# A change to a kernel

A Trainium2 kernel in Tile. Each change is traced through the code before it is run; then its result is given, and at the end why.

## The inputs

From the reference program:

~~~python
D_MODEL = 1024
BATCH = 1
SEQ = 256
DEPTH = 1
CHUNK = 64
N_ATTN_HEADS = 8
HEAD_DIM = 64
D_ATTN = N_ATTN_HEADS * HEAD_DIM
D_LRU = D_MODEL - D_ATTN
N_LRU_BLOCKS = 8
LRU_BLOCK = D_LRU // N_LRU_BLOCKS
CONV_WIDTH = 4
LRU_C = 8.0
N_IDX_HEADS = 8
IDX_DIM = 64
TOPK_MAX = 256
Q_BLOCK = 128
NUM_BUCKETS = 32
MAX_DISTANCE = 128
D_FF = 2816
N_MOD = 9
EPS = 1e-6
SPLIT_SIZES = (D_ATTN, D_ATTN, D_ATTN, N_IDX_HEADS * IDX_DIM, IDX_DIM, N_IDX_HEADS, D_LRU, D_LRU)
D_IN = sum(SPLIT_SIZES)
DEPTH_2 = 2
HGRN_WIDTH = D_MODEL // 4
HGRN_HEADS = HGRN_WIDTH // HEAD_DIM
HGRN_KEY_DIM = HEAD_DIM
HGRN_VAL_DIM = HEAD_DIM
HGRN_KEY_WIDTH = HGRN_HEADS * HGRN_KEY_DIM
HGRN_CHUNK = 64
ATTN_WIDTH = 3 * D_MODEL // 8
ATTN_HEADS = ATTN_WIDTH // HEAD_DIM
DILATED_PAIRS = ((128, 1), (512, 4), (2048, 16))
ATTN_BLOCK = 128
MAX_DISTANCE_2 = 2048
SSM_WIDTH = D_MODEL - HGRN_WIDTH - ATTN_WIDTH
SSM_HEADS = SSM_WIDTH // HEAD_DIM
SSM_GROUPS = 2
SSM_STATE = 128
SSM_CONV = 4
def setup_inputs(seed=0):
    out = dict(first_inputs(seed))
    for name, value in second_inputs(seed + 1).items():
        if name != "x":
            out[name + "_2"] = value
    return out
def setup_inputs(seed=0):
    import zlib
    import numpy as np
    out = dict(_drawn_inputs(seed))
    spreads = {}
    factors = {'lru_conv_b': 3.131,
     'lru_b_a': 8.0,
     'lru_b_i': 8.0,
     'hgrn_norm_w_2': 8.0,
     'q_norm_w_2': 8.0,
     'k_norm_w_2': 8.0,
     'rel_bias_2': 5.023,
     'ssm_conv_b_2': 3.081,
     'ssm_d_2': 8.0,
     'ssm_norm_w_2': 3.837,
     'ffn_norm_w_2': 8.0,
     'peer_w_query_2': 3.271,
     'peer_sub_keys_2': 3.271,
     'peer_down_2': 3.576,
     'peer_up_2': 3.219}
    for name, (base, spread) in spreads.items():
        noise = np.random.default_rng([zlib.crc32(name.encode()), seed]).standard_normal(out[name].shape)
        drawn = base * np.exp(spread * noise) if base else spread * noise
        out[name] = jnp.asarray(drawn.astype(out[name].dtype))
    for name, factor in factors.items():
        out[name] = (out[name] * factor).astype(out[name].dtype)
    return out
~~~

## The kernel

This version passes the check below. Parts that the changes do not touch are left out, as marked.

~~~python
import math
import numpy as np
import concourse.bass as bass
import concourse.tile as tile
from concourse import mybir
F32 = mybir.dt.float32
F32R = mybir.dt.float32r
F16 = mybir.dt.float16
I32 = mybir.dt.int32
U32 = mybir.dt.uint32
AF = mybir.ActivationFunctionType
ALU = mybir.AluOpType
# ... lines 13 to 44 left out
def constants():
# ... lines 46 to 48 left out
    after = (i[:, None] > i[None, :]).astype(np.float32)
# ... lines 50 to 68 left out
    for a, half in enumerate((64, 32, 16, 8, 4, 2, 1)):
# ... lines 70 to 82 left out
def layout(inp):
# ... lines 84 to 88 left out
    parts, at = [], 0
    def col(name, a):
# ... lines 91 to 93 left out
        parts.append(a)
        at += a.shape[1]
    col("bada", f["b_ada"][0])
    for n in ("ffn1_pre_g", "ffn1_post_g", "mix_pre_g", "mix_post_g", "ffn2_pre_g", "ffn2_post_g"):
# ... lines 98 to 130 left out
    for a, n in enumerate(("lru_w_a", "lru_w_i")):
# ... lines 132 to 135 left out
    for l in range(2):
# ... lines 137 to 152 left out
        row = np.concatenate([f["ssm_dt_bias_2"][l], f["ssm_a_log_2"][l], np.repeat(f["ssm_d_2"][l], 64),
                              f["ssm_norm_w_2"][l], np.tile(f["hgrn_norm_w_2"][l], 4)])
        o[f"rows{l}"] = row.reshape(1, -1)
    return {k: np.ascontiguousarray(v) for k, v in o.items()}
ROW = {"dtb": (0, 6), "alog": (6, 12), "d": (12, 396), "snorm": (396, 780), "hnorm": (780, 1036)}
def program(tc, I, out, dbg=None, stop=None):
    nc = tc.nc
    V, S, T, G = nc.vector, nc.scalar, nc.tensor, nc.gpsimd
# ... lines 161 to 163 left out
    cst = es.enter_context(tc.tile_pool(name="cst", bufs=1))
    ring = es.enter_context(tc.tile_pool(name="ring", bufs=4))
    tiny = es.enter_context(tc.tile_pool(name="tiny", bufs=4))
    mm = es.enter_context(tc.tile_pool(name="mm", bufs=4, space=PSUM))
    acc = es.enter_context(tc.tile_pool(name="acc", bufs=2, space=PSUM))
    dram = es.enter_context(tc.tile_pool(name="dram", bufs=1, space=bass.MemoryType.DRAM))
    def bank(name="b"):
        return mm.tile([128, 512], F32, name="mm", tag="mm")
    x = cst.tile([128, 2, 1024], F32, name="x")
    for tb in range(2):
# ... lines 174 to 179 left out
    ident, upto, after = (cpk[:, 128 * i:128 * i + 128] for i in range(3))
# ... lines 181 to 192 left out
        raw = ring.tile([128, 1024], F32, name="raw", tag="raw")
        nc.sync.dma_start(raw[:, :n], ap)
        return raw
    def split(raw, n=1024, at=None):
        if at is None:
            hi = ring.tile([128, 1024], F32R, name="whi", tag="whi", bufs=RING)
# ... lines 199 to 201 left out
        S.copy(hi[:, :n], raw[:, :n])
# ... lines 203 to 207 left out
        e.tensor_tensor(lo[:, :n], raw[:, :n], hi[:, :n].bitcast(F32), ALU.subtract)
# ... lines 209 to 211 left out
    def split_act(pool, src, n, name, bufs=1):
        hi = pool.tile([128, n], F32R, name=name + "h", bufs=bufs)
        lo = pool.tile([128, n], F32R, name=name + "l", bufs=bufs)
        S.copy(hi, src)
        V.tensor_tensor(lo, src, hi.bitcast(F32), ALU.subtract)
# ... lines 217 to 225 left out
        S.activation(scr, src, AF.Square, accum_out=ss)
        return ss
    hh = [cst.tile([128, 4, 256], F32R, name=f"hh{i}") for i in range(2)]
    hl = [cst.tile([128, 4, 256], F32R, name=f"hl{i}") for i in range(2)]
    def scoped(name):
        return tc.tile_pool(name=name, bufs=1, reuse_waits="tile")
    def put_parts(ps, tb, g, scale, shift, pool):
        c = slice(tb * 128, tb * 128 + 128)
        hi, lo = hh[g][:, :, c], hl[g][:, :, c]
        if scale is not None:
            h32 = pool.tile([128, 4, 128], F32, name="h32", bufs=3)
            if shift is None:
                V.tensor_tensor(h32, ps, scale[:, 4 * g:4 * g + 4, None].to_broadcast([128, 4, 128]), ALU.mult)
            else:
                for k in range(4):
                    q = 4 * g + k
                    if k < 2:
                        V.tensor_scalar(h32[:, k], ps[:, k], scale[:, q:q + 1], shift[:, q:q + 1], op0=ALU.mult, op1=ALU.add)
                    else:
                        S.activation(h32[:, k], ps[:, k], AF.Identity, bias=shift[:, q:q + 1], scale=scale[:, q:q + 1])
            ps = h32
        S.copy(hi, ps)
        V.tensor_tensor(lo, ps, hi.bitcast(F32), ALU.subtract)
    def norm_tb(tb, scale, shift, pool):
# ... lines 250 to 252 left out
        V.tensor_scalar(dg, ident, r, None, op0=ALU.mult)
        for g in range(2):
            ps = bank().rearrange("p (k n) -> p k n", k=4)
            for k in range(4):
                T.matmul(ps[:, k], x[:, tb, (4 * g + k) * 128:(4 * g + k + 1) * 128], dg, start=True, stop=True)
            put_parts(ps, tb, g, scale, shift, pool)
    def begin(update, scale, shift, values=None, spare=None):
        ws, pss = [], [None, None]
        if values is not None:
            aps, per, n = values
            at = [spare.tile([128, 1024], F32R, name=f"spare{p}") for p in "hl"]
            ws = [weights(ap, per * n) for ap in aps[:3]] + [weights(aps[3], per * n, at)]
        with scoped("norm") as pool:
            for tb in range(2):
                update(tb)
                norm_tb(tb, scale, shift, pool)
                if values is not None:
                    pss[tb] = bank()[:, :n]
                    proj_t1(pss[tb], ws, per, n, tb)
        return pss
    def hT(part, k, lo=0, n=256):
        return (hh if part == 0 else hl)[k // 4][:, k % 4, lo:lo + n]
# ... lines 275 to 280 left out
    def proj_t1(ps, ws, per, n, tb, c0=0):
        for c, w in enumerate(ws):
# ... lines 283 to 288 left out
    def rows_of(ys, parts, tb, held, first, last):
        c = slice(tb * 128, tb * 128 + 128)
        for k, (hi, lo) in held:
            ph, pl = parts(k)
            for p_, w_ in ((ph, hi), (ph, lo), (pl, hi)):
                for h in range(2):
                    w = slice(h * 512, h * 512 + 512)
                    T.matmul(ys[tb][:, h], p_[:, c], w_[:, w], start=k == first and p_ is ph and w_ is hi,
                             stop=k == last and p_ is pl)
    def bank2():
        return acc.tile([128, 2, 512], F32, name="b2", tag="y")
    def acc_pair():
        return [acc.tile([128, 2, 512], F32, name=f"y{tb}", tag="y") for tb in range(2)]
    class Weave:
        def __init__(self):
            self.live = []
        def add(self, *gens):
            self.live += gens
        def step(self, n=1):
            for _ in range(n):
                if self.live:
                    g = self.live.pop(0)
                    if next(g, 1) is None:
                        self.live.append(g)
        def drain(self):
            while self.live:
                self.step()
# ... lines 316 to 325 left out
        raw = load(I["wada"][j, k])
        V.scalar_tensor_tensor(mscr, raw, 1.0, sc, op0=ALU.mult, op1=ALU.mult, accum_out=modp[:, q:q + 1])
# ... lines 328 to 335 left out
    def pace(gen, rate):
        owed = 0.0
        while True:
            owed += rate
            while owed >= 1.0:
                owed -= 1.0
                next(gen, None)
            yield
# ... lines 344 to 347 left out
    def post_row(i, j, g, by, pool):
        V.scalar_tensor_tensor(pst[:, i], mod[:, j * 8:j * 8 + 8], by, colv(g), op0=ALU.mult, op1=ALU.mult)
        row = pool.tile([128, 1024], F32, name="mrow")
        for h in range(2):
            ps = bank()
            dg = pool.tile([128, 512], F32, name="mdiag", bufs=1)
            for k in range(4):
                V.tensor_scalar(dg[:, k * 128:(k + 1) * 128], ident, pst[:, i, 4 * h + k:4 * h + k + 1], None, op0=ALU.mult)
            T.matmul(ps, ones, dg, start=True, stop=True)
            S.copy(row[:, h * 512:(h + 1) * 512], ps)
        return row
    def residual(ys, row, pool):
        def update(tb):
# ... lines 361 to 363 left out
            V.scalar_tensor_tensor(scr, y, r, row, op0=ALU.mult, op1=ALU.mult)
# ... lines 365 to 370 left out
    def ffn(name, pool, scope, extra, row_of, first):
# ... lines 372 to 374 left out
        for f in range(NFF):
            if f < len(first):
                ps = first[f]
            else:
                ps = bank().rearrange("p (a n) -> p a n", a=2)
# ... lines 380 to 386 left out
            S.copy(hdh[:, f], hd)
            V.tensor_tensor(hdl[:, f], hd, hdh[:, f].bitcast(F32), ALU.subtract)
            if f >= len(first):
                next(extra)
                next(extra)
            if f == NFF - 3:
                row = row_of()
# ... lines 394 to 397 left out
        held = []
        for k in range(NFF):
            at = None
            if k >= NFF - TAIL:
                at = [tail.tile([128, 1024], F32R, name=f"tail{k}{p}") for p in "hl"]
            held.append((k, weights(dn[k], at=at)))
            next(extra)
            if at is None:
# ... lines 406 to 408 left out
        for tb in range(2):
            rows_of(ys, parts, tb, held, 0, NFF - 1)
        return ys, row, tail
# ... lines 412 to 415 left out
        V.tensor_scalar(t[1], t[0], 2.0, None, op0=ALU.add)
# ... lines 417 to 419 left out
        V.tensor_scalar(t[2], t[1], 1.0 / 19, None, op0=ALU.mult)
        for k in range(8, 0, -1):
            V.scalar_tensor_tensor(t[2], t[2], 1.0 / (2 * k + 1), t[1], op0=ALU.add, op1=ALU.mult)
        V.scalar_tensor_tensor(t[2], t[2], 1.0, t[0], op0=ALU.add, op1=ALU.mult)
        V.tensor_scalar(t[3], z, 0.0, None, op0=ALU.max)
        V.scalar_tensor_tensor(t[4], t[2], 2.0, t[3], op0=ALU.mult, op1=ALU.add)
        return t[4]
    def bias_rows(name, rel, oh, rows, heads, pool):
        w = pool.tile([rows, heads], F32, name="brel" + name)
        if rows > 32:
            V.memset(w, 1.0)
        nc.scalar.dma_start(w[:32], I[rel])
        o = pool.tile([rows, 512], F32, name="boh" + name)
        nc.scalar.dma_start(o, I[oh])
        ps = bank()
        T.matmul(ps[:heads], w, o, start=True, stop=True)
        r = pool.tile([heads, 384], F32, name="brow" + name)
        S.copy(r, ps[:heads, :384])
        d = dram.tile([heads, 128, 384], F32, name="bd" + name)
        nc.scalar.dma_start(d, r[:, None, :].to_broadcast([heads, 128, 384]))
        return d
    def bias_load(d, heads, pool):
        t = pool.tile([128, heads, 256], F32, name="bias")
        a = d[:]
        G.dma_start(t, bass.AP(tensor=a.tensor, offset=a.offset + 127, ap=[[383, 128], [128 * 384, heads], [1, 256]]))
        return t
    def attend(pool, tb, heads, qT, kT, bias, extra, PTs, rcs):
        nk = (tb + 1) * 128
        off = 256 - nk
        sm = pool.tile([128, heads], F32, name=f"sm{tb}")
        PT = pool.tile([128, heads, nk], F32, name=f"prT{tb}", tag=f"prT{tb}")
        for h0 in range(0, heads // 2, 2):
            n = min(2, heads // 2 - h0)
            pss = bank2().rearrange("p a (i n) -> p a i n", i=2)
            for i in range(n):
                for a in range(2):
                    r = slice(a * 64, a * 64 + 64)
                    T.matmul(pss[:, a, i, :nk], qT[r, h0 + i, tb * 128:tb * 128 + 128], kT[r, h0 + i, :nk], start=True, stop=True)
            L = pool.tile([128, 2, 2, 256], F32, name="lg", bufs=2)
            nm = pool.tile([128, 2, 2], F32, name="nm", bufs=2)
            Lv = L[:, :, :n, :nk]
            V.tensor_tensor(Lv, pss[:, :, :n, :nk], bias[:, 2 * h0:2 * h0 + 2 * n, off:].rearrange("p (i a) n -> p a i n", a=2), ALU.add)
            if extra is not None:
                V.tensor_tensor(Lv, Lv, extra[:, None, None, :nk].to_broadcast([128, 2, n, nk]), ALU.add)
            V.tensor_reduce(nm[:, :, :n], Lv, axis=AX.X, op=ALU.max)
            V.tensor_scalar(nm[:, :, :n], nm[:, :, :n], -1.0, None, op0=ALU.mult)
            for a in range(2):
                for i in range(n):
                    h = 2 * (h0 + i) + a
                    S.activation(L[:, a, i, :nk], L[:, a, i, :nk], AF.Exp, bias=nm[:, a, i:i + 1], accum_out=sm[:, h:h + 1])
            yield
            for a in range(2):
                pt = bank().rearrange("p (i n) -> p i n", i=2)
                for i in range(n):
                    for sb in range(tb + 1):
                        c = slice(sb * 128, sb * 128 + 128)
                        T.transpose(pt[:, i, c], L[:, a, i, c], ident)
                S.copy(PT[:, 2 * h0 + a:2 * h0 + a + 2 * n - 1:2], pt[:, :n, :nk])
            yield
        rc = pool.tile([128, heads], F32, name=f"rc{tb}")
        V.reciprocal(rc, sm)
        PTs[tb], rcs[tb] = PT, rc
    def attend_v(tb, heads, PT, rc, v, o_sb):
        po = bank()
        for h in range(heads):
            for sb in range(tb + 1):
                T.matmul(po[:, h * 64:h * 64 + 64], PT[:, h, sb * 128:sb * 128 + 128], v[:, sb, h * 64:h * 64 + 64],
                         start=sb == 0, stop=sb == tb)
        V.tensor_tensor(o_sb.rearrange("p (h d) -> p h d", h=heads), po[:, :heads * 64].rearrange("p (h d) -> p h d", h=heads),
                        rc[:, :, None].to_broadcast([128, heads, 64]), ALU.mult)
    def rsqrt(pool, a, rows, w, name):
        y = pool.tile([rows, w], F32, name=name + "y")
        u = pool.tile([rows, w], F32, name=name + "u")
        yi, ui = y.bitcast(I32), u.bitcast(I32)
        V.tensor_scalar(ui, a.bitcast(I32), 1, None, op0=ALU.arith_shift_right)
        V.tensor_scalar(yi, ui, -1.0, float(0x5f3759df), op0=ALU.mult, op1=ALU.add)
        for _ in range(3):
# ... lines 497 to 500 left out
    def first_tiles(pool):
        with scoped("first") as p2:
            xT = p2.tile([128, 8, 256], F32, name="xT")
            for tb in range(2):
# ... lines 505 to 508 left out
                for g in range(2):
                    ps = bank().rearrange("p (k n) -> p k n", k=4)
                    for k in range(4):
                        T.matmul(ps[:, k], x[:, tb, (4 * g + k) * 128:(4 * g + k + 1) * 128], dg, start=True, stop=True)
                    S.copy(xT[:, 4 * g:4 * g + 4, tb * 128:tb * 128 + 128], ps)
            banks = [bank().rearrange("p (a n) -> p a n", a=2) for _ in range(4)]
            for _ in range(2):
                b2 = bank2()
                banks += [b2[:, u].rearrange("p (a n) -> p a n", a=2) for u in range(2)]
            for k in range(8):
                mod_col(1, k)
                mod_col(0, k)
                c = slice(k, k + 1)
                V.tensor_tensor(mod[:, 8 + k:9 + k], modp[:, 8 + k:9 + k], colv("bada")[:, 8 + k:9 + k], ALU.add)
                V.scalar_tensor_tensor(scl[:, 0, c], mod[:, 8 + k:9 + k], 1.0, colv("ffn1_pre_g")[:, c], op0=ALU.add, op1=ALU.mult)
                V.tensor_tensor(mod[:, c], modp[:, c], colv("bada")[:, c], ALU.add)
                h32 = p2.tile([128, 256], F32, name="h32", bufs=2)
                V.tensor_scalar(h32, xT[:, k], scl[:, 0, c], mod[:, c], op0=ALU.mult, op1=ALU.add)
                S.copy(hT(0, k), h32)
                V.tensor_tensor(hT(1, k), h32, hT(0, k).bitcast(F32), ALU.subtract)
                for u in range(2):
                    hi, lo = (v.rearrange("p (f a m) -> p f a m", a=2, m=128) for v in weights(I["ffn1_k"][k, u]))
                    for f in range(NEARLY // 2):
                        for a in range(2):
                            ps = banks[u * (NEARLY // 2) + f][:, a]
                            T.matmul(ps, hi[:, f, a], hT(0, k), start=k == 0 and a == 0, stop=False)
                            T.matmul(ps, hi[:, f, a], hT(1, k), start=False, stop=False)
                            T.matmul(ps, lo[:, f, a], hT(0, k), start=False, stop=k == 7 and a == 1)
            return banks
    def run_ffn(name, i, j0, js, post_g, nxt):
        with tc.tile_pool(name=name, bufs=1, reuse_waits="tile") as pool:
            first = first_tiles(pool) if name == "ffn1" else []
            more = mods_of(js)
            scope = ExitStack()
            ys, row, tail = ffn(name, pool, scope, pace(more, max(len(js) * 8.0 / 46, 0.25)), lambda: post_row(i, j0 + 2, post_g, 0.5, pool), first)
            for _ in more:
                pass
# ... lines 546 to 557 stand in the diff
            w.step(step)
    def begin_mix1(update, pool):
        pre_scale(1, 4, "mix_pre_g")
        return begin(update, scl[:, 1], mod[:, 24:32], ([I["win_v"][c] for c in range(4)], 2, 512), pool)
    def begin_ffn2(update, pool):
        pre_scale(2, 7, "ffn2_pre_g")
        begin(update, scl[:, 2], mod[:, 48:56])
    share[0] = SHARE_FFN1
    pv = run_ffn("ffn1", 0, 0, [2, 3, 4, 5], "ffn1_post_g", begin_mix1)
    say("x1", x)
    if stop == "x1":
        es0.close()
        es.close()
        return
    with tc.tile_pool(name="pre", bufs=1) as pre:
        bt1 = bias_rows("a", "rel1", "oh1", 32, 8, pre)
        bt2 = bias_rows("b", "rel2", "oh2", 33, 6, pre)
    def mixer1(pool, pv, nxt):
        v = pool.tile([128, 2, 512], F32, name="v")
        for tb in range(2):
            S.copy(v[:, tb], pv[tb])
# ... lines 579 to 585 stand in the diff
        xp = pool.tile([128, 4, 259], F32, name="xp")
        gl = pool.tile([128, 4, 256], F32, name="gl")
        G.memset(xp[:, :, 0:3], 0.0)
# ... lines 589 to 604 stand in the diff
            sp = softplus(pool, nlam, 4, "spl")
            sp8 = pool.tile([128, 2, 4], F32, name="sp8")
            V.tensor_scalar(sp8[:, 0], sp, -8.0, None, op0=ALU.mult)
            V.tensor_scalar(sp8[:, 1], sp, 4.0, None, op0=ALU.mult)
            yield
            for t in range(4):
                S.activation(xc[:, t], xp[:, t, 0:256], AF.Identity, bias=colv("lru_conv_b")[:, t:t + 1], scale=colv("lconv0")[:, t:t + 1])
                for j in range(1, 4):
                    V.scalar_tensor_tensor(xc[:, t], xp[:, t, j:j + 256], colv(f"lconv{j}")[:, t:t + 1], xc[:, t],
                                           op0=ALU.mult, op1=ALU.add)
                yield
            for t in range(4):
                ps = bank().rearrange("p (a n) -> p a n", a=2)
                for a in range(2):
                    T.matmul(ps[:, a], bd[:, a, t], xc[:, t], start=True, stop=True)
                S.activation(gr[:, t], ps[:, 0], AF.Sigmoid, bias=colv("lru_b_a")[:, t:t + 1])
                S.activation(gi[:, t], ps[:, 1], AF.Sigmoid, bias=colv("lru_b_i")[:, t:t + 1])
                V.tensor_tensor(gi[:, t], gi[:, t], xc[:, t], ALU.mult)
                if t % 2:
                    yield
            th = pool.tile([128, 4, 256], F32, name="th", tag="qi")
            for t in range(4):
                S.activation(th[:, t], gr[:, t], AF.Tanh, scale=sp8[:, 1, t:t + 1])
            for t in range(4):
                S.activation(gr[:, t], gr[:, t], AF.Exp, scale=sp8[:, 0, t:t + 1])
            S.activation(th, th, AF.Sqrt)
            yield
            for t in range(4):
                V.scalar_tensor_tensor(th[:, t], gr[:, t], 1.0, th[:, t], op0=ALU.add, op1=ALU.mult)
# ... lines 634 to 640 stand in the diff
            yield
            ps = bank()
            for t in range(4):
                T.matmul(ps[:, :256], ones, xc[:, t], start=t == 0, stop=t == 3)
            lr = pool.tile([128, 256], F32, name="lr")
            V.tensor_scalar(lr, ps[:, :256], 1.0 / 512, EPS, op0=ALU.mult, op1=ALU.add)
# ... lines 647 to 655 stand in the diff
                nk = (tb + 1) * 128
                for h0 in (0, 2):
                    pss = bank2().rearrange("p a (i n) -> p a i n", i=2)
                    for i in range(2):
                        for e in range(2):
                            r = slice(e * 64, e * 64 + 64)
                            T.matmul(pss[:, e, i, :nk], qi[r, h0 + i, tb * 128:tb * 128 + 128], ki[r, :nk], start=True, stop=True)
                    rlt = pool.tile([128, 2, 2, 256], F32, name="rl", tag="lg", bufs=2)
                    S.activation(rlt[:, :, :, :nk], pss[:, :, :, :nk], AF.Relu)
                    a = am[tb]
                    for e in range(2):
                        for i in range(2):
                            h = 2 * (h0 + i) + e
                            g = wT[:, tb, h:h + 1]
                            if h == 0:
                                V.tensor_scalar(a[:, :nk], rlt[:, e, i, :nk], g, None, op0=ALU.mult)
                            else:
                                V.scalar_tensor_tensor(a[:, :nk], rlt[:, e, i, :nk], g, a[:, :nk], op0=ALU.mult, op1=ALU.add)
                    yield
            for tb in range(2):
                nk = (tb + 1) * 128
                a = am[tb]
                V.memset(a[0:64, nk - 64:nk], FILL)
                m8 = pool.tile([128, 8], F32, name="m8", bufs=2)
                for u in range(8):
                    V.max(m8, a[:, :nk])
                    V.match_replace(a[:, :nk], m8, a[:, :nk], TAKEN)
# ... lines 683 to 712 stand in the diff
            yield
            scr = pool.tile([128, 512], F16, name="atscr", bufs=2)
            r = rstd_of(sumsq(o, 512, scr), 512)
            dg = pool.tile([128, 128], F32, name="adg", bufs=2)
            V.tensor_scalar(dg, ident, r, None, op0=ALU.mult)
            yield
            ps = bank().rearrange("p (k n) -> p k n", k=4)
            for kk in range(4):
                T.matmul(ps[:, kk], o[:, kk * 128:(kk + 1) * 128], dg, start=True, stop=True)
# ... lines 722 to 736 stand in the diff
            rows_of(ys, parts, tb, held, 4, 3)
        nxt(residual(ys, row, pool), pool)
    share[0] = SHARE_MIX1
    with tc.tile_pool(name="mix1", bufs=1, reuse_waits="tile") as pool:
        mixer1(pool, pv, begin_ffn2)
    say("x2", x)
    if stop == "x2":
        es0.close()
        es.close()
        return
    def begin_mix2(l):
        def go(update, pool):
            return begin(update, colv(f"attn_norm{l}"), None, ([I[f"win2_t{l}0"][c] for c in range(4)], 2, 512), pool)
        return go
    share[0] = 0.0
    pv = run_ffn("ffn2", 2, 6, [8], "ffn2_post_g", begin_mix2(0))
    es0.close()
    say("x3", x)
    if stop == "x3":
        es.close()
        return
    def mixer2(l, pool, pv, nxt):
        tk = pool.tile([128, 2, 1280], F32, name="tk")
        hv, hg, av, sz = tk[:, :, 0:256], tk[:, :, 256:512], tk[:, :, 512:896], tk[:, :, 896:1280]
        for tb in range(2):
            S.copy(hv[:, tb], pv[tb][:, 0:256])
            S.activation(hg[:, tb], pv[tb][:, 256:512], AF.Silu)
        bias2 = bias_load(bt2, 6, pool)
        lev = pool.tile([128, 8, 128], I32, name="lev")
        G.dma_start(lev.rearrange("p a n -> p (a n)"), I["lev"].rearrange("p a n -> p (a n)"))
        sel = pool.tile([12, 6, 128], F32, name="sel")
# ... lines 768 to 770 left out
        def row(n):
# ... lines 772 to 774 left out
        hq = pool.tile([128, 2, 256], F32, name="hq")
        fg = pool.tile([128, 2, 256], F32, name="fg")
        aq = pool.tile([128, 3, 256], F32, name="aq")
        ak = pool.tile([128, 3, 256], F32, name="ak")
# ... lines 779 to 786 left out
        def tokens(c, n, step, put):
            pss = [bank()[:, :n] for _ in range(2)]
            for i in range(4):
                ws = [weights(I[f"win2_t{l}{c}"][i], 2 * n)]
                for tb in range(2):
                    proj_t1(pss[tb], ws, 2, n, tb, i)
                if i < 3:
                    w.step(step)
            for tb in range(2):
                put(tb, pss[tb])
            w.step(step)
        halves = (64, 32, 16, 8, 4, 2, 1, 0, 128)
        def level_z(half):
            if half == 0:
                return hq, hk
            Z = pool.tile([128, 2, 256], F32, name="Z", bufs=3)
            if half == 128:
                for t in range(2):
                    V.tensor_scalar(Z[:, t, 0:128], b[:, t, 0:128], b[:, t, 127:128], -1.0, op0=ALU.subtract, op1=ALU.mult)
# ... lines 806 to 808 left out
                V.tensor_tensor(Z[:, :, 128:256], Z[:, :, 128:256], hq[:, :, 128:256], ALU.mult)
            else:
# ... lines 811 to 815 left out
                V.tensor_tensor(zb[:, :, 0], mid, bb[:, :, 0], ALU.subtract)
                V.tensor_tensor(zb[:, :, 1], bb[:, :, 1], mid, ALU.subtract)
                S.activation(Z, Z, AF.Exp)
                V.tensor_tensor(zb[:, :, 0], zb[:, :, 0], view(hk)[:, :, 0], ALU.mult)
                V.tensor_tensor(zb[:, :, 1], zb[:, :, 1], view(hq)[:, :, 1], ALU.mult)
            return Z, Z
        def level_a(a, half, qs, ks):
            pss = bank2().rearrange("p a (b t n) -> p a b t n", b=2, t=2)
            for t in range(2):
                for tb in range(1 if half == 128 else 2):
                    cs = slice(tb * 128, tb * 128 + 128)
                    cq = slice(128, 256) if half == 128 else cs
                    for p in range(2):
                        r = slice(p * 64, p * 64 + 64)
                        T.matmul(pss[:, p, tb, t], ks[r, t, cs], qs[r, t, cq], start=True, stop=True)
            if half == 128:
                S.copy(A[:, :, 2], pss[:, :, 0])
            else:
                V.copy_predicated(A[:, :, 0:2].rearrange("p a b t n -> p a (b t) n"),
                                  lev[:, None, a:a + 1].to_broadcast([128, 2, 4, 128]),
                                  pss.rearrange("p a b t n -> p a (b t) n"))
        def hgrn():
            if l == 1:
                e = [pool.tile([128, 2], F32, name=f"lb{i}") for i in range(5)]
                V.tensor_tensor(e[2], colv("hlb0"), colv("hlb1"), ALU.max)
                for i in range(2):
                    V.tensor_tensor(e[i], colv(f"hlb{i}"), e[2], ALU.subtract)
# ... lines 843 to 848 left out
                V.tensor_tensor(e[3], e[3], e[0], ALU.subtract)
                V.tensor_scalar(e[4], e[3], -1.0, 1.0, op0=ALU.mult, op1=ALU.add)
                for t in range(2):
                    V.tensor_scalar(fg[:, t], fg[:, t], e[4][:, t:t + 1], e[3][:, t:t + 1], op0=ALU.mult, op1=ALU.add)
            V.tensor_scalar(hk, fg, -1.0, 1.0, op0=ALU.mult, op1=ALU.add)
            S.activation(fg, fg, AF.Ln)
            for t in range(2):
                for tb in range(2):
                    c = slice(tb * 128, tb * 128 + 128)
                    V.tensor_tensor_scan(b[:, t, c], ones, fg[:, t, c], 0.0, ALU.mult, ALU.add)
# ... lines 859 to 861 left out
            for a, half in enumerate(halves):
# ... lines 863 to 866 left out
            for tb in range(2):
                ps = bank()
# ... lines 869 to 875 left out
                S.copy(o, ps[:, :256])
# ... lines 877 to 882 left out
                V.tensor_tensor(o, o, row("hnorm"), ALU.mult)
                V.tensor_tensor(mix[tb][:, 0:256], o, hg[:, tb], ALU.mult)
                yield
        PT, rc = [None, None], [None, None]
        def dilated():
            ps = bank()
            sq = pool.tile([128, 6, 256], F32, name="sq", tag="prT1")
            for i, s in enumerate((aq, ak)):
# ... lines 891 to 901 left out
            for i in range(0, 6, 2):
                ps = bank()
                for u in range(2):
                    s = (aq if i + u < 3 else ak)[:, (i + u) % 3]
# ... lines 906 to 909 left out
            w.add(attend(pool, 0, 6, aq, ak, bias2, None, PT, rc), attend(pool, 1, 6, aq, ak, bias2, None, PT, rc))
# ... lines 911 to 913 left out
        py = []
        def mamba():
            dt = softplus(pool, zt.rearrange("p a h -> p (a h)"), 12, "spd").rearrange("p (a h) -> p a h", a=2)
            na = pool.tile([128, 6], F32, name="na")
            S.activation(na, row("alog"), AF.Exp)
# ... lines 919 to 923 left out
            for h in range(7):
                prev = la
                if h < 6:
                    la = []
                    for tb in range(2):
                        t = pool.tile([128, 128], F32, name=f"la{tb}", bufs=2)
                        V.tensor_scalar(t, after, dta[:, tb, h:h + 1], None, op0=ALU.mult)
                        la.append(t)
                if h > 0:
                    ps = bank()
# ... lines 934 to 939 left out
                    Ws.append(W)
# ... lines 941 to 944 left out
            for g in range(2):
                ps = bank()
# ... lines 947 to 950 left out
                S.copy(t[:, 1], ps[:, 128:256])
                V.tensor_tensor(t[:, 2], ps[:, 256:384], upto, ALU.mult)
                bc.append(t)
                yield
            for tb in range(2):
                ps = bank()
                for t in range(3):
                    T.transpose(ps[:, t * 128:t * 128 + 128], xc[:, t, tb * 128:tb * 128 + 128], ident)
                S.copy(xt[:, tb], ps[:, :384])
                V.tensor_tensor(yd[tb], xt[:, tb], row("d"), ALU.mult)
                yield
            py.extend(bank() for _ in range(2))
# ... lines 963 to 975 left out
        def mamba_end(tb):
# ... lines 977 to 981 left out
            for g in range(2):
                S.activation(s2[:, g * 192:g * 192 + 192], y[:, g * 192:g * 192 + 192], AF.Square, accum_out=ss[:, g:g + 1])
            r = rstd_of(ss, 192, 2)
            for g in range(2):
                c = slice(g * 192, g * 192 + 192)
                V.scalar_tensor_tensor(mix[tb][:, 640 + g * 192:832 + g * 192], y[:, c], r[:, g:g + 1], row("snorm")[:, c],
                                       op0=ALU.mult, op1=ALU.mult)
        def put_mix(tb, k0, n):
            ps = bank().rearrange("p (k n) -> p k n", k=4)
            for k in range(n):
                T.transpose(ps[:, k], mix[tb][:, (k0 + k) * 128:(k0 + k + 1) * 128], ident)
            c = slice(tb * 128, tb * 128 + 128)
            for g in range(2):
                lo, hi = max(k0, 4 * g), min(k0 + n, 4 * g + 4)
                if lo < hi:
                    p, u = ps[:, lo - k0:hi - k0], slice(lo - 4 * g, hi - 4 * g)
                    S.copy(hh[g][:, u, c], p)
                    V.tensor_tensor(hl[g][:, u, c], p, hh[g][:, u, c].bitcast(F32), ALU.subtract)
        def conv(t):
            S.activation(xc[:, t], xb[:, t, 0:256], AF.Identity, bias=colv(f"sconvb{l}")[:, t:t + 1], scale=colv(f"sconv{l}0")[:, t:t + 1])
            for j in range(1, 4):
                V.scalar_tensor_tensor(xc[:, t], xb[:, t, j:j + 256], colv(f"sconv{l}{j}")[:, t:t + 1], xc[:, t],
                                       op0=ALU.mult, op1=ALU.add)
        def convs():
            for t in range(7):
                while t >= len(ready):
                    yield
                conv(t)
                yield
            S.activation(xc, xc, AF.Silu)
# ... lines 1012 to 1022 stand in the diff
            S.copy(av[:, tb], ps[:, 0:384])
        tokens(1, 390, 2, put_av)
        w.add(convs(), mamba())
# ... lines 1026 to 1032 stand in the diff
                yield
            attend_v(0, 6, PT[0], rc[0], av, mix[0][:, 256:640])
            while PT[1] is None:
                yield
            attend_v(1, 6, PT[1], rc[1], av, mix[1][:, 256:640])
        w.add(values())
        while PT[1] is None or len(w.live) > 1:
            w.step()
        for tb in range(2):
            put_mix(tb, 0, 2)
            put_mix(tb, 2, 3)
        ys = acc_pair()
        def parts(k):
            return hT(0, k), hT(1, k)
        for k in range(5):
            held = [(k, weights(I[f"wout2_{l}"][k]))]
            for tb in range(2):
                rows_of(ys, parts, tb, held, 0, 7)
                w.step(2)
        w.drain()
        held = [(k, weights(I[f"wout2_{l}"][k])) for k in range(5, 8)]
        for tb in range(2):
            mamba_end(tb)
        for tb in range(2):
            put_mix(tb, 5, 3)
            rows_of(ys, parts, tb, held, 0, 7)
        say(f"mix{l}a", mix[0])
        say(f"mix{l}b", mix[1])
        nxt(plain(ys), pool)
    def topk_steps(l, pool, keep):
        qT = pool.tile([128, 8, 256], F32, name="qT")
        sk = pool.tile([128, 256], F32, name="sk")
        G.dma_start(sk, I[f"skeys{l}"])
        for hp in range(4):
            ps = bank().rearrange("p (a n) -> p a n", a=2)
# ... lines 1068 to 1070 left out
            S.copy(qT[:, 2 * hp:2 * hp + 2], ps)
# ... lines 1072 to 1075 left out
        for tb in range(2):
            sv = pool.tile([128, 8, 2, 16], F32, name="sv", bufs=2)
            si = pool.tile([128, 8, 2, 16], U32, name="si", bufs=2)
            for hp in range(4):
                ps = bank()
                for a in range(2):
                    T.matmul(ps[:, a * 256:a * 256 + 256], qT[:, 2 * hp + a, tb * 128:tb * 128 + 128], sk, start=True, stop=True)
                s = pool.tile([128, 4, 128], F32, name="s", bufs=3)
                S.copy(s.rearrange("p a n -> p (a n)"), ps)
# ... lines 1085 to 1117 left out
            for h in range(8):
                for kk in range(16):
                    scr = pool.tile([128, 50], F32, name="cscr", bufs=2)
                    V.scalar_tensor_tensor(scr, iota[:, 0:50], pf[:, h, kk:kk + 1], code[:, h], op0=ALU.is_equal, op1=ALU.mult,
                                           accum_out=ch[:, h * 16 + kk:h * 16 + kk + 1])
                    if kk % 8 == 7:
                        yield
            g = pool.tile([128, 8, 16], F32, name="gate", bufs=2)
            V.tensor_tensor(g, top, top[:, :, 0:1].to_broadcast([128, 8, 16]), ALU.subtract)
# ... lines 1127 to 1131 left out
            ps = bank()
# ... lines 1133 to 1143 left out
            V.tensor_tensor(gT[:, 1, c], gT[:, 0, c], g16, ALU.subtract)
            V.tensor_copy(gT[:, 0, c], g16)
            yield
    def peer(l, nxt):
        with ExitStack() as st:
# ... lines 1149 to 1158 left out
            next(steps)
# ... lines 1160 to 1162 left out
            def gates():
                for t0 in range(0, 256, 4):
                    ps = bank().rearrange("p (t n) -> p t n", t=4)
# ... lines 1166 to 1174 left out
                    for u in range(2):
# ... lines 1176 to 1180 left out
                        if m < half:
                            S.activation(store[u][:, m:, t0:t0 + 4], ps[:, :, u * half + m:(u + 1) * half].rearrange("p t n -> p n t"),
                                         AF.Copy, scale=1.0 / GATE_SCALE)
# ... lines 1184 to 1188 left out
            for n in range(0, 128, 2):
                ps = bank().rearrange("p (a n) -> p a n", a=2)
# ... lines 1191 to 1202 left out
                if picking:
                    for _ in range(TOPK_STEP):
                        if next(steps, 1) is not None:
# ... lines 1206 to 1215 left out
                else:
                    paid += groups
                    while paid >= 1.0:
                        paid -= 1.0
                        next(gs, 1)
            for _ in gs:
                pass
# ... lines 1223 to 1227 left out
            parts = [[c0.tile([128, 2, 256], F32R, name=f"c{p}") for p in "hl"], [hh[0], hl[0]], [hh[1], hl[1]]]
# ... lines 1229 to 1231 left out
            for i, (n, m) in enumerate(groups):
                if n == 0:
                    cp.close()
                    p2.close()
                    tail = st.enter_context(tc.tile_pool(name="uptail", bufs=1, reuse_waits="tile"))
                last = i == len(groups) - 1
                if last:
                    ch, cl = (tail.tile([128, 4, 256], F32R, name=f"c{p}") for p in "hl")
# ... lines 1240 to 1243 left out
                S.copy(ch, c)
                V.tensor_tensor(cl, c, ch.bitcast(F32), ALU.subtract)
                for a in range(m):
                    at = [tail.tile([128, 1024], F32R, name=f"tail{a}{p}") for p in "hl"] if last else None
                    held.append(((i, a), weights(I[f"pup{l}"][n + a], at=at)))
# ... lines 1249 to 1256 left out
        for tb in range(2):
# ... lines 1258 to 1291 left out
~~~

## The check

Each version is built for the chip and then run in the instruction-level simulator with its race detector on. The run must end, and the outputs must be finite and agree with the reference within bounds. A version can fail by a data race, a semaphore race, a deadlock, NaN or inf, wrong values, a read of memory that it has not written, or a refusal by the build. The simulator fills memory that was never written with NaN and refuses most reads of bytes that still belong to an earlier tile. Tile gives a tile its slot at its first write; tiles of one tag take their slots in the order in which the code first writes them, while other ready work may be reordered; a deadlock over slots is found when the kernel is built.

## Change 1, to the kernel above

~~~diff
--- before.py
+++ after.py
@@ -546,12 +546,14 @@
             got = nxt(residual(ys, row, tail), tail)
             scope.close()
             return got
-    def tiles_f(ap, t, w, step, put):
+    def tiles_f(ap, t, w, tick, put, step=1):
         for a in range(0, len(t), 2):
             ps = bank().rearrange("p (a n) -> p a n", a=2)
             m = min(2, len(t) - a)
             for b in range(m):
                 proj_f(ps[:, b], [v.rearrange("p (k m) -> p k m", k=8) for v in weights(ap[t[a + b]])])
+                if tick is not None:
+                    next(tick)
                 if b < m - 1:
                     w.step(step)
             put(a, m, ps[:, :m])
@@ -579,7 +581,7 @@
         bias1 = bias_load(bt1, 8, pool)
         bd = pool.tile([128, 2, 4, 128], F32, name="lrubd")
         G.dma_start(bd.rearrange("p a b m -> p (a b m)"), I["lru_bd"])
-        qi = pool.tile([128, 4, 256], F32, name="qi")
+        qi = pool.tile([128, 4, 256], F32, name="qi", tag="qi")
         ki = pool.tile([128, 256], F32, name="ki")
         q = pool.tile([128, 4, 256], F32, name="q")
         k = pool.tile([128, 4, 256], F32, name="k")
@@ -589,16 +591,14 @@
         wT = pool.tile([128, 2, 8], F32, name="wT")
         lru = pool.tile([128, 4, 256], F32, name="lru")
         xc = pool.tile([128, 4, 256], F32, name="xc")
-        gr = pool.tile([128, 4, 256], F32, name="gr")
-        gi = pool.tile([128, 4, 256], F32, name="gi")
+        gr = pool.tile([128, 4, 256], F32, name="gr", tag="gr")
+        gi = pool.tile([128, 4, 256], F32, name="gi", tag="gi")
+        lp = []
         am = [pool.tile([128, 256], F32, name=f"sc{tb}") for tb in range(2)]
         w = Weave()
         more = mods_of([6, 7])
         ap = I["win_f"]
         mg = colv("merge_g")
-        def gemv():
-            for _ in more:
-                yield
         def recur():
             nlam = pool.tile([128, 4], F32, name="nlam")
             V.tensor_scalar(nlam, colv("lru_lambda"), -1.0, None, op0=ALU.mult)
@@ -634,7 +634,6 @@
                 V.tensor_tensor(gi[:, t], gi[:, t], th[:, t], ALU.mult)
                 V.tensor_tensor_scan(lru[:, t], gr[:, t], gi[:, t], 0.0, ALU.mult, ALU.add)
                 yield
-        def recur_end():
             S.activation(gl, gl, AF.Gelu_apprx_tanh)
             V.tensor_tensor(lru, lru, gl, ALU.mult)
             S.activation(xc, lru, AF.Square)
@@ -647,9 +646,10 @@
             lr = rsqrt(pool, lr, 128, 256, "lrn")
             for t in range(4):
                 V.scalar_tensor_tensor(lru[:, t], lru[:, t], mg[:, 4 + t:5 + t], lr, op0=ALU.mult, op1=ALU.mult)
-            S.copy(hh[1], lru)
-            V.tensor_tensor(hl[1], lru, hh[1].bitcast(F32), ALU.subtract)
-            yield
+            for u, tag in enumerate(("gr", "gi")):
+                lp.append(pool.tile([128, 4, 256], F32R, name=f"lp{u}", tag=tag))
+            S.copy(lp[0], lru)
+            V.tensor_tensor(lp[1], lru, lp[0].bitcast(F32), ALU.subtract)
         def pick():
             rl = {}
             for tb in range(2):
@@ -683,30 +683,29 @@
                     if u % 2:
                         yield
                 V.tensor_scalar(a[:, :nk], a[:, :nk], TAKEN, OUT, op0=ALU.not_equal, op1=ALU.mult)
-        tiles_f(ap, range(13, 17), w, 1, lambda t, m, ps: S.copy(xp[:, t:t + m, 3:259], ps))
-        w.add(recur())
-        tiles_f(ap, range(0, 4), w, 1, lambda t, m, ps: S.activation(qi[:, t:t + m], ps, AF.Copy, scale=0.125))
-        tiles_f(ap, range(4, 5), w, 1, lambda t, m, ps: S.copy(ki[:, None], ps))
+        PT = [None, None]
+        rc = [None, None]
+        tick = pace(more, 0.6)
+        tiles_f(ap, range(0, 4), w, tick, lambda t, m, ps: S.activation(qi[:, t:t + m], ps, AF.Copy, scale=0.125))
+        tiles_f(ap, range(4, 5), w, tick, lambda t, m, ps: S.copy(ki[:, None], ps))
         ps = bank()
         proj_f(ps[:8, :256], [u[:, :64].rearrange("p (k m) -> p k m", k=8) for u in weights(I["win_w"], 64)])
         wi = pool.tile([8, 256], F32, name="wi")
         S.activation(wi, ps[:8, :256], AF.Copy, scale=8.0 ** -0.5)
-        w.step(1)
+        row = post_row(1, 5, "mix_post_g", 1.0, pool)
         ps = bank()
         for tb in range(2):
             T.transpose(ps[:, tb * 8:tb * 8 + 8], wi[:, tb * 128:tb * 128 + 128], ident[:8, :8])
         S.copy(wT.rearrange("p a b -> p (a b)"), ps[:, :16])
-        w.add(pick(), gemv())
-        tiles_f(ap, range(5, 9), w, 3, lambda t, m, ps: S.activation(q[:, t:t + m], ps, AF.Copy, scale=0.125))
-        tiles_f(ap, range(9, 13), w, 3, lambda t, m, ps: S.copy(k[:, t:t + m], ps))
+        w.add(pick())
+        tiles_f(ap, range(13, 17), w, tick, lambda t, m, ps: S.copy(xp[:, t:t + m, 3:259], ps))
+        w.add(recur())
+        tiles_f(ap, range(17, 21), w, tick, lambda t, m, ps: S.copy(gl[:, t:t + m], ps), 2)
+        tiles_f(ap, range(5, 9), w, tick, lambda t, m, ps: S.activation(q[:, t:t + m], ps, AF.Copy, scale=0.125), 2)
+        tiles_f(ap, range(9, 13), w, tick, lambda t, m, ps: S.copy(k[:, t:t + m], ps), 2)
         w.drain()
-        PT = [None, None]
-        rc = [None, None]
-        row = post_row(1, 5, "mix_post_g", 1.0, pool)
         w.add(attend(pool, 0, 8, q, k, bias1, am[0], PT, rc), attend(pool, 1, 8, q, k, bias1, am[1], PT, rc))
-        tiles_f(ap, range(17, 21), w, 3, lambda t, m, ps: S.copy(gl[:, t:t + m], ps))
-        w.add(recur_end())
-        w.drain()
+        w.step(2)
         def values(tb):
             o = pool.tile([128, 512], F32, name=f"at{tb}")
             attend_v(tb, 8, PT[tb], rc[tb], v, o)
@@ -722,15 +721,20 @@
             put_parts(ps, tb, 0, mg, None, pool)
             yield
         def parts(kk):
+            if kk >= 4:
+                return lp[0][:, kk - 4], lp[1][:, kk - 4]
             return hT(0, kk), hT(1, kk)
         ys = acc_pair()
-        w.add(values(0), values(1))
         for kk in range(4, 8):
             held = [(kk, weights(I["wout"][kk]))]
             for tb in range(2):
                 rows_of(ys, parts, tb, held, 4, 3)
-                w.step(1)
+                w.step(2)
         w.drain()
+        w.add(values(0), values(1))
+        w.drain()
+        for _ in more:
+            pass
         at = [pool.tile([128, 1024], F32R, name=f"last{p}") for p in "hl"]
         held = [(kk, weights(I["wout"][kk], at=at if kk == 3 else None)) for kk in range(4)]
         for tb in range(2):
@@ -1012,11 +1016,11 @@
             ready.append("x")
             yield
         ready = []
-        tiles_f(ap, range(0, 2), w, 0, lambda t, m, ps: S.activation(hq[:, t:t + m], ps, AF.Copy, scale=0.125))
-        tiles_f(ap, range(2, 4), w, 0, lambda t, m, ps: S.activation(fg[:, t:t + m], ps, AF.Sigmoid))
+        tiles_f(ap, range(0, 2), w, None, lambda t, m, ps: S.activation(hq[:, t:t + m], ps, AF.Copy, scale=0.125), 0)
+        tiles_f(ap, range(2, 4), w, None, lambda t, m, ps: S.activation(fg[:, t:t + m], ps, AF.Sigmoid), 0)
         w.add(hgrn())
-        tiles_f(ap, range(4, 7), w, 1, lambda t, m, ps: S.copy(aq[:, t:t + m], ps))
-        tiles_f(ap, range(7, 10), w, 1, lambda t, m, ps: S.copy(ak[:, t:t + m], ps))
+        tiles_f(ap, range(4, 7), w, None, lambda t, m, ps: S.copy(aq[:, t:t + m], ps), 1)
+        tiles_f(ap, range(7, 10), w, None, lambda t, m, ps: S.copy(ak[:, t:t + m], ps), 1)
         w.add(dilated())
         def put_av(tb, ps):
             V.tensor_tensor(zt[:, tb], ps[:, 384:390], row("dtb"), ALU.add)
@@ -1026,7 +1030,7 @@
         def put_xb(t, m, ps):
             S.copy(xb[:, t:t + m, 3:259], ps)
             ready.extend(range(m))
-        tiles_f(ap, range(10, 17), w, 3, put_xb)
+        tiles_f(ap, range(10, 17), w, None, put_xb, 3)
         tokens(2, 384, 3, lambda tb, ps: S.activation(sz[:, tb], ps, AF.Silu))
         def values():
             while PT[0] is None:
~~~

### Trace

1. Hunks in order.
   - `tiles_f` becomes `(ap, t, w, tick, put, step=1)` and calls `next(tick)` after each `proj_f`.
   - `qi`, `gr` and `gi` get explicit tags, and a list `lp` appears. `gemv` goes.
   - `recur_end` is fused into `recur`.
   - The LRU split now goes to two F32R tiles `lp0` and `lp1` on tags "gr" and "gi", instead of `hh[1]`, `hl[1]`.
   - The projection order changes. `post_row(1, 5, ...)` moves up.
   - `gl` is projected after `recur` is added.
   - After the drain both `attend` generators are added, with only `w.step(2)`.
   - `parts` reads `lp` for kk >= 4. The `wout` loop for kk 4..7 steps the weave by 2. `values` come after it. `for _ in more` finishes the mods.
   - Mixer 2 calls pass `None` and explicit steps. Pools touched: `mm` (4 banks), `acc` tag "y" (2 slots of 2 banks), `pool`, `ring`.

2. Call forms. Does each printed call bind correctly? `tiles_f(ap, range(0, 4), w, tick, lambda...)` binds step=1, and `..., 2)` binds step=2. Mixer 2 gives `None`, a lambda, then 0, 1 or 3, with `put_xb, 3` for the last. The guard `if tick is not None` covers `None`. `pace` loops for ever, so `next(tick)` cannot raise StopIteration. The printed calls bind.

3. Mods. There are 4+1+4+4+4+4 = 21 ticks at 0.6, about 12 advances of `more`. The body of `mods_of` is left out. Whatever remains is finished by `for _ in more: pass`, which stands before `nxt(residual(...))`, and that is where `pre_scale(2, 7, ...)` and `mod[:, 48:56]` are read. The early `post_row` reads `mod[:, 40:48]`, j = 5, from the `ffn1` list `[2, 3, 4, 5]`, drained in `run_ffn`. Both sources precede their readers.

4. Does the fused `recur` read `gl` before it is projected? Steps of `recur` before the Gelu: 1 (sp8), 4 (convolutions), 2 (gates, yield at t = 1 and 3), 1 (Sqrt), 4 (scans), so 12 yields, and the Gelu is in step 13. After `w.add(recur())` the live list is [pick, recur]. `tiles_f(17..20)` with step 2: first group 2 steps, put `gl[0:2]`, 2 steps; second group 2 steps, put `gl[2:4]`. By the last put there were 6 steps, 3 of them for `recur`, which has reached convolution t = 1. `gl` is written in full ten steps before its read. `xp` is likewise complete, since `range(13, 17)` comes before the add.

5. Tags "gr" and "gi". `lp0` is first written by `S.copy(lp[0], lru)`. The last reads of `gr` and `gi` are the four scans, earlier in the same generator, and `lru` depends on them. `lp1` goes to "gi" under the same order. Size is 4 KiB per partition for each, equal to the earlier tiles. `w.drain()` before the attends completes `recur`, so `lp` has both entries before `parts(4)` indexes it. `lp[0][:, kk - 4]` has shape [128, 256], sliced `[:, c]` in `rows_of`, as for `hT`. The F32R producers are ACT and DVE writing SBUF, legal operands.

6. Tag "qi". `th` shares the slot of `qi`. `pick` reads `qi` in its first four steps; `tiles_f(13..16)` with step 1 gives exactly 4 steps to `pick` alone (2 groups, 2 each). So all `qi` reads are traced before `recur` is even added. This place is looser than before.

7. Banks of `mm`. In `tiles_f` one `ps` stays open across `w.step(2)`. The heaviest step there is the gates step of `recur`, with 2 banks, next to `pick`, whose score steps use `bank2`. With 1 open and 2 new, 4 slots suffice.

8. Tag "y". `bank2()` and `acc_pair()` both allocate from `acc`, tag "y", bufs=2. Who takes the slots after the drain?
   - `w.add(attend(0), attend(1))`, `w.step(2)`: each runs its h0 = 0 part up to the first yield. `pss = bank2()...` is written by each: call these A0.0 and A1.0. Each is read by the add into `Lv`, so both get released.
   - `ys = acc_pair()`: no slot yet, since a slot comes at first write.
   - kk = 4, tb = 0: `rows_of(ys, ..., 4, 3)` does the start matmul into `ys[0]`, the first write. It takes the slot of A0.0. `w.step(2)` runs the transposes of h0 = 0 in both attends, on `bank()`.
   - kk = 4, tb = 1: the first write of `ys[1]` takes the slot of A1.0. `w.step(2)`: attend 0 resumes with h0 = 2, because `range(0, heads // 2, 2)` with heads = 8 is 0, 2. It calls `bank2()` again and its matmuls write `pss` (A0.2); attend 1 does the same (A1.2).
   
   The order of first writes on "y" is therefore A0.0, A1.0, ys0, ys1, A0.2, A1.2. A0.2 can start only when ys0 is released.

9. When is ys0 released? Its accumulation runs with first = 4, last = 3: kk 4..7, then kk 0..3 after `values`. The reader is `update` of `residual(ys, row, pool)`, called inside `nxt` at the end. The kk 0..3 matmuls read `hT(0, kk)` and `hT(1, kk)`, written by `put_parts(ps, tb, 0, mg, None, pool)` inside `values`. `values` reads `PT[tb]` and `rc[tb]` through `attend_v(tb, 8, ...)`, which loops h over 8 heads. Heads 4..7 of `PT` and `sm` come from the h0 = 2 part, that is from A0.2 and A1.2.
   Cycle: A0.2 waits for the release of ys0; the release waits for the residual read; that waits for the kk 0..3 matmuls; they wait for `values`; `values` waits for A0.2.

10. Could reordering break the cycle? Moving A0.2 ahead of ys1 would be needed, but tiles of one tag are first written in code order. Is there a third slot? `acc` has `bufs=2`, each [128, 2, 512] F32 = 4 KiB = 2 banks; with the 4 banks of `mm` this is all 8 banks of PSUM. In the earlier form `w.drain()` stood between the attends and `acc_pair()`, and what was woven into the loop was `values`, which uses only `bank()`. The `w.drain()` now standing after the loop is too late.

11. Remaining places. In mixer 2 the loop `while PT[1] is None or len(w.live) > 1` still precedes its `acc_pair()`, and the step counts equal the old ones. Nothing else is found.

12. Weighing. Only the "y" cycle is a fault, and it holds on every schedule: two live accumulators occupy both slots while the second half of both attends needs one. It should appear when Tile allocates slots at build time, before any value is computed. The forecast is a deadlock.

Verdict before the run: it deadlocks (chance of passing: 3 in 100).

### Result

The version deadlocked.

~~~text
DeadlockException: Deadlock detected!
Tile b2_3482 (needed by I-3483, InstMatmult from kernel.py::457) is waiting for a slot of tag 'y' of pool 'acc' (bufs=2); all of that tag's slots are held by y0_3442, y1_3443.
Tile whi_3839 (needed by I-3841, InstTensorCopy from kernel.py::202) is waiting for a slot of tag 'whi' (without tag= or offset=, a tile's tag is its name) of pool 'ring' (bufs=3); all of that tag's slots are held by whi_3673, whi_3679, whi_3685.
Tile raw_3970 (needed by I-3971, InstDMACopy from kernel.py::194) is waiting for a slot of tag 'raw' (without tag= or offset=, a tile's tag is its name) of pool 'ring' (bufs=4); all of that tag's slots are held by raw_3837, raw_3867, raw_3904, raw_3934.
If the tiles on a line above must be live at the same time, raise bufs= for their tag or give some of them another tag.
  line 1292, in kernel: with tile.TileContext(nc) as tc:
~~~

## Trying a fix

Steps 8 to 10 found this: b2_3482 is the third `bank2()` tile, A0.2, and y0_3442 and y1_3443 hold both slots of tag 'y'. The whi and raw lines are the queue behind. All four score tiles must be first written before `ys`.

~~~diff
--- before.py
+++ after.py
@@ -706,5 +706,5 @@
         w.drain()
         w.add(attend(pool, 0, 8, q, k, bias1, am[0], PT, rc), attend(pool, 1, 8, q, k, bias1, am[1], PT, rc))
-        w.step(2)
+        w.step(6)
         def values(tb):
             o = pool.tile([128, 512], F32, name=f"at{tb}")
~~~

Six round-robin steps trace scores, transposes and scores again for both attends, so A0.2 and A1.2 precede `ys` on tag 'y', and their adds release both slots. The last transposes and `rc` need four steps; the loop offers sixteen, using only `bank()`. `lg` reuse follows the first transposes. The remaining risk is a second fault, in left-out lines, that the deadlock hid; a pass is likely. Chance of passing: 88 in 100.

The patched version passed the check.

The pass confirms the slot order on tag 'y' and rules out a hidden second fault in the check; nothing was run on a chip. The patch cures the fault and keeps the change, but it traces the `h0 = 0` transposes and the `h0 = 2` scores before the `wout` loop; only the `h0 = 2` transposes and `rc` are still woven into it. "All four score tiles must be first written before `ys`" is too strong: scores taken from `bank()` in `attend` would leave the tag too.

## Why change 1 failed

The deciding rule is in the stated check: tiles of one tag are first written in code order, so a later score tile cannot pass the accumulators first written before it. Here those accumulators hold both slots, and their own later operands depend on the score tile. Before the change, a `w.drain()` stood between the attends and `acc_pair()`, so both attends had finished by then, and the loop wove only `values`, which takes its banks from `mm`.

On a chip. The build stops while the instructions are being ordered, so no program exists and nothing reaches a chip.

The trace in hindsight. The forecast was right. Step 8 decided it with the order of first writes, and step 9 closed the cycle. Step 8 is too narrow where it says that A0.2 can start only when ys0 is released: a release of ys1 would serve as well. That does not open the cycle, because the last matmuls of ys1 need `values(1)`, which needs A1.2, and A1.2 is first written after A0.2. The recounts hold: 21 ticks giving 12 advances, 12 yields before the Gelu, 4 steps to `pick`, 8 PSUM banks. Step 3 rests partly on the left-out body of `mods_of`. Step 11 closes mixer 2 thinly: `len(w.live) > 1` lets one generator outlive the loop, and `hgrn` likely uses `bank2()` through `level_a`, though its calls are not printed. The kernel before the change has the same mixer 2 loop, step counts and `attend`, and it passes, which settles this for slots. The patched version leaves the fused `recur`, the shared tags and the projection order of steps 4 to 7 as they were, and its pass bears those steps out. The `raw` and `whi` waits were not foreseen.

To carry over. When generators are woven into an accumulation instead of being drained before it, list every tile they still have to allocate on the accumulators' tag. Check whether the tag has a slot free for them beside the accumulators, and if not, whether the release of the accumulators, through their later operands or their last reader, depends on those tiles.
